# A change to a kernel

A Trainium2 kernel in Tile. Each change is traced through the code before it is run; then its result is given, and at the end why.

## The inputs

From the reference program:

~~~python
D_MODEL = 1024
BATCH = 1
SEQ = 1024
DEPTH = 1
HEAD_DIM = 64
D_MIX = D_MODEL
A_WIDTH = D_MIX // 4
A_HEADS = A_WIDTH // HEAD_DIM
B_WIDTH = D_MIX // 2
B_HEADS = B_WIDTH // HEAD_DIM
B_KV_HEADS = B_HEADS // 4
B_GROUP = B_HEADS // B_KV_HEADS
WINDOW = 128
C_WIDTH = D_MIX // 4
C_HEADS = C_WIDTH // HEAD_DIM
CHUNK = 64
D_FF = (11 * D_MODEL) // 4
CONV_WIDTH = 3
PLE_DIM = 256
ROPE_THETA = 10000.0
EPS = 1e-6
PART_SIZES = [A_WIDTH, A_WIDTH, A_WIDTH, A_WIDTH,
              B_WIDTH, B_KV_HEADS * HEAD_DIM, B_KV_HEADS * HEAD_DIM,
              C_WIDTH, C_WIDTH, C_WIDTH, C_WIDTH]
D_IN = int(sum(PART_SIZES))
SPLITS = [int(v) for v in np.cumsum(PART_SIZES)[:-1]]
kernel_name = "hybrid_hgrn2_swa_retention_trunk"
_drawn_inputs = setup_inputs
def setup_inputs(seed: int = 0) -> dict:
    key = jax.random.key(seed)
    ks = jax.random.split(key, 20)
    nrm = lambda k, shape, scale: jax.random.normal(k, shape, jnp.float32) * scale
    x = nrm(ks[0], (BATCH, SEQ, D_MODEL), 1.0)
    p = nrm(ks[1], (DEPTH, BATCH, SEQ, PLE_DIM), 1.0)
    offset = jax.random.randint(ks[2], (BATCH, 1), 0, 4096, dtype=jnp.int32)
    positions = (offset + jnp.arange(SEQ, dtype=jnp.int32)[None, :]).astype(jnp.int32)
    return {
        "x": x,
        "p": p,
        "positions": positions,
        "attn_norm": 1.0 + nrm(ks[3], (DEPTH, D_MODEL), 0.02),
        "w_in": nrm(ks[4], (DEPTH, D_MODEL, D_IN), D_MODEL ** -0.5),
        "hgrn_lb": nrm(ks[5], (DEPTH, A_WIDTH), 0.5),
        "hgrn_gnorm": 1.0 + nrm(ks[6], (DEPTH, A_WIDTH), 0.02),
        "attn_sinks": nrm(ks[7], (DEPTH, B_HEADS), 1.0),
        "w_out": nrm(ks[8], (DEPTH, D_MIX, D_MODEL), 0.5 * D_MIX ** -0.5),
        "ffn_norm": 1.0 + nrm(ks[9], (DEPTH, D_MODEL), 0.02),
        "w_gate": nrm(ks[10], (DEPTH, D_MODEL, D_FF), D_MODEL ** -0.5),
        "w_up": nrm(ks[11], (DEPTH, D_MODEL, D_FF), D_MODEL ** -0.5),
        "conv_w": nrm(ks[12], (DEPTH, CONV_WIDTH, D_FF), CONV_WIDTH ** -0.5),
        "conv_b": nrm(ks[13], (DEPTH, D_FF), 0.02),
        "w_down": nrm(ks[14], (DEPTH, D_FF, D_MODEL), 0.5 * D_FF ** -0.5),
        "ple_norm": 1.0 + nrm(ks[15], (DEPTH, D_MODEL), 0.02),
        "w_ple_gate": nrm(ks[16], (DEPTH, D_MODEL, D_MODEL), D_MODEL ** -0.5),
        "w_ple_proj": nrm(ks[17], (DEPTH, PLE_DIM, D_MODEL), 0.5 * PLE_DIM ** -0.5),
        "final_norm": 1.0 + nrm(ks[18], (D_MODEL,), 0.02),
    }
def setup_inputs(seed=0):
    import zlib
    import numpy as np
    out = dict(_drawn_inputs(seed))
    spreads = {}
    factors = {'attn_norm': 6.364,
     'hgrn_gnorm': 8.0,
     'attn_sinks': 200.0,
     'ffn_norm': 6.621,
     'conv_b': 21.901,
     'ple_norm': 200.0,
     'final_norm': 24.334,
     'p': 3.026,
     'w_ple_gate': 4.531,
     'w_ple_proj': 3.029}
    for name, (base, spread) in spreads.items():
        noise = np.random.default_rng([zlib.crc32(name.encode()), seed]).standard_normal(out[name].shape)
        drawn = base * np.exp(spread * noise) if base else spread * noise
        out[name] = __import__('jax').numpy.asarray(drawn.astype(out[name].dtype))
    for name, factor in factors.items():
        out[name] = (out[name] * factor).astype(out[name].dtype)
    return out
~~~

## The kernel

This version passes the check below. Parts that the changes do not touch are left out, as marked.

~~~python
import functools
from contextlib import ExitStack
import numpy as np
import concourse.bass as bass
import concourse.tile as tile
from concourse import mybir
from concourse._compat import with_exitstack
F32 = mybir.dt.float32
F32R = mybir.dt.float32r
I32 = mybir.dt.int32
U8 = mybir.dt.uint8
AF = mybir.ActivationFunctionType
ALU = mybir.AluOpType
AX = mybir.AxisListType
PSUM = bass.MemoryType.PSUM
P = 128
T = 1024
D = 1024
KD = D // P
NC = T // P
NF = 22
EPS = 1e-6
# ... lines 23 to 30 stand in the diff
LATE = ("bq1", "bq2", "bq3", "cg0", "cg1")
C_G1, C_G2, C_G3, C_G4 = 0, 8, 16, 24
C_CW, C_CB, C_GN, C_LB = 32, 32 + 66, 32 + 88, 32 + 90
N_SM = 32 + 92
TWO_PI = 2.0 * np.pi
def _parts():
    parts, rest = [], TWO_PI
    for _ in range(3):
        m, e = np.frexp(rest)
        p = np.ldexp(np.round(m * 256.0), int(e) - 8)
        parts.append(float(p))
        rest -= p
    parts.append(float(np.float32(rest)))
    return parts
PI_PARTS = _parts()
MAGIC = float(1.5 * 2**23)
PI_IN = float(np.nextafter(np.float32(np.pi), np.float32(0)))
DBG = []
@with_exitstack
def trunk(ctx: ExitStack, tc: tile.TileContext, a, out, dbg):
    nc = tc.nc
    V, S, G, TE = nc.vector, nc.scalar, nc.gpsimd, nc.tensor
    cp = ctx.enter_context(tc.tile_pool(name="const", bufs=1))
    big = ctx.enter_context(tc.tile_pool(name="big", bufs=16))
    wp = ctx.enter_context(tc.tile_pool(name="wp", bufs=2))
# ... lines 56 to 59 left out
    def pg(name):
        return ps.tile([P, H2], F32, tag="g", bufs=3, name=name)
    def b1(name):
        return ps.tile([P, H2], F32, tag="b1", bufs=5, name=name)
    def half(h):
        return slice(h * H2, (h + 1) * H2)
    def chunk(c):
        return slice(c * P, (c + 1) * P)
    def split_w(raw, shape, name, e=V):
        hi = wp.tile(shape, F32R, tag="whi", bufs=2, name=f"wh_{name}")
        S.copy(hi, raw)
        lo = wp.tile(shape, F32R, tag="wlo", bufs=2, name=f"wl_{name}")
        e.tensor_tensor(out=lo, in0=raw, in1=hi.bitcast(F32), op=ALU.subtract)
        return hi, lo
    def load_w(src, nk, name, n=P, e=V):
        with tc.high_priority(offset=3000):
            raw = wp.tile([P, nk, n], F32, tag="wraw", bufs=1, name=f"wr_{name}")
            nc.sync.dma_start(raw, src)
            return split_w(raw, [P, nk, n], name, e)
    def mm3(o, wh, wl, xh, xl, first, last, on=False):
        TE.matmul(o, wh, xh, start=first, stop=False, skip_group_check=on)
        TE.matmul(o, wh, xl, start=False, stop=False, skip_group_check=on)
        TE.matmul(o, wl, xh, start=False, stop=last, skip_group_check=on)
    ident = cp.tile([P, P], F32, name="ident")
    small = cp.tile([P, N_SM], F32, name="small")
    ones = cp.tile([P, 2], F32, name="ones")
    rs1 = cp.tile([P, T], F32, tag="rs", bufs=1, name="rs1")
    G.memset(ones, 1.0)
    def col(i):
        return small[:, i:i + 1]
    def rsqrt(y, v, n, pool):
        h = pool.tile([P, n], F32, tag="rq_h", bufs=2, name="rq_h")
        t = pool.tile([P, n], F32, tag="rq_t", bufs=2, name="rq_t")
        V.tensor_scalar(out=t.bitcast(I32), in0=v.bitcast(I32), scalar1=1, scalar2=None,
                        op0=ALU.logical_shift_right)
        V.tensor_scalar(out=y.bitcast(I32), in0=t.bitcast(I32), scalar1=-1.0, scalar2=float(0x5F3759DF),
                        op0=ALU.mult, op1=ALU.add)
        V.tensor_scalar(out=h, in0=v, scalar1=-0.5, scalar2=None, op0=ALU.mult)
        for _ in range(3):
            V.tensor_tensor(out=t, in0=y, in1=y, op=ALU.mult)
            V.tensor_tensor(out=t, in0=t, in1=h, op=ALU.mult)
            V.scalar_tensor_tensor(out=y, in0=t, scalar=1.5, in1=y, op0=ALU.add, op1=ALU.mult)
    def rms_sum(acc, cols, name, rest=None):
        n = (cols.stop - cols.start) // P
        pt = b1(f"ss_{name}")
        for c in range(n):
            ac = slice(cols.start + c * P, cols.start + (c + 1) * P)
# ... lines 107 to 109 left out
        v = cp.tile([P, 8], F32, tag="rb_v", bufs=2, name=f"rb_v{name}")
        y = cp.tile([P, 8], F32, tag="rb_y", bufs=2, name=f"rb_y{name}")
        V.tensor_scalar(out=v[:, :n], in0=pt[:, :n], scalar1=1.0 / D, scalar2=EPS, op0=ALU.mult, op1=ALU.add)
        rsqrt(y[:, :n], v[:, :n], n, cp)
        return y[:, :n]
    def rms_spread(y, name):
        pb = b1(f"rb_{name}")
# ... lines 117 to 120 left out
    def rms_bc(acc, rs, cols, name, rest=None):
        y = rms_sum(acc, cols, name, rest)
        n = y.shape[-1]
        for c0 in range(0, n, 4):
            m = min(4, n - c0)
            pb = rms_spread(y[:, c0:c0 + m], name)
            if rs is None:
                return pb
            S.copy(rs[:, cols.start + c0 * P:cols.start + (c0 + m) * P], pb)
# ... lines 130 to 140 left out
    xh, xl = [], []
    acc = ap.tile([P, T], F32, tag="zq", bufs=2, name="acc1")
    first = [[(pg if n * 2 + h < 3 else b1)(f"z_{FT[n]}{h}") for h in range(2)] for n in range(NS)]
    S.copy(ones[:, 1:2], ones[:, 0:1])
    idle = ap.tile([P, H2], F32, tag="st", bufs=2, name="idle")
    V.memset(idle, 0.0)
    pt = b1("idle")
# ... lines 148 to 150 left out
    with tc.high_priority(offset=100000):
        xs = [ap.tile([P, T], F32, tag="zg", bufs=4, name=f"x{k}") for k in range(4)]
        xs += [ap.tile([P, T], F32, tag=t, bufs=1, name=f"x{4 + k}") for k, t in enumerate(("ob", "zo"))]
        both = ap.tile([P, 2, T], F32, tag="ob2", bufs=1, name="x67")
        xs += [both[:, k, :] for k in range(2)]
        for k in range(KD):
            x = xs[k]
            hi = big.tile([P, T], F32R, tag="big", name=f"xh{k}")
            lo = big.tile([P, T], F32R, tag="big", name=f"xl{k}")
            if k % 2 == 0:
                raw = ap.tile([P, 2, NS * P], F32, tag=("s0", "s1", "kt", "zt")[k // 2], bufs=1, name=f"wr_s{k}")
                nc.sync.dma_start(raw, a["w_first"][k // 2])
            for h in range(2):
                nc.sync.dma_start(x[:, half(h)], a["xT"][k][:, half(h)])
            if k % 2 == 0:
                wh, wl = split_w(raw, [P, 2, NS * P], f"s{k}")
            for h in range(2):
                S.mul(hi[:, half(h)], x[:, half(h)], col(C_G1 + k))
                V.scalar_tensor_tensor(out=lo[:, half(h)], in0=x[:, half(h)], scalar=col(C_G1 + k),
                                       in1=hi[:, half(h)].bitcast(F32), op0=ALU.mult, op1=ALU.subtract)
            if k == 0:
                S.square(acc, x)
            else:
                sq = ap.tile([P, T], F32, tag="zv", bufs=2, name=f"sq{k}")
                S.square(sq, x)
                V.tensor_tensor(out=acc, in0=acc, in1=sq, op=ALU.add)
            xh.append(hi)
            xl.append(lo)
            for n in range(NS):
                for h in range(2):
                    w = slice(n * P, n * P + P)
                    mm3(first[n][h], wh[:, k % 2, w], wl[:, k % 2, w], hi[:, half(h)], lo[:, half(h)],
                        k == 0, k == KD - 1)
# ... lines 184 to 188 left out
    G.tensor_copy(lmask, lm32)
    S.dma_start(sink, a["sinks"].to_broadcast([P, 8]))
    V.tensor_scalar(out=nsink, in0=sink, scalar1=-1.0, scalar2=None, op0=ALU.mult)
    def project(name, post):
        wh, wl = load_w(a["w_in"][FT.index(name) - NS], KD, name, e=G if name in LATE else V)
        os = [pg(f"z_{name}{h}") for h in range(2)]
        steps = [(h, k) for h in range(2) for k in range(KD)]
        if name == FT[-1]:
            steps = [(h, k) for k in range(KD) for h in range(2)]
        for n, (h, k) in enumerate(steps):
            mm3(os[h], wh[:, k, :], wl[:, k, :], xh[k][:, half(h)], xl[k][:, half(h)], k == 0, k == KD - 1)
            if n % 4 == 3 and n < 2 * KD - 1:
                yield 2.6
        post(os)
# ... lines 203 to 222 left out
    def zt(name, tag, bufs):
        return ap.tile([P, T], F32, tag=tag, bufs=bufs, name=name)
# ... lines 225 to 228 left out
    def transposed(src, name, evac):
        for h in range(2):
            pt = b1(f"{name}{h}")
            for c in range(4):
                TE.transpose(pt[:, chunk(c)], src[:, chunk(h * 4 + c)], ident)
            evac(h, pt.rearrange("p (c d) -> p c d", c=4))
    def token_major(src, name, tag, bufs):
        t = ap.tile([P, NC, P], F32, tag=tag, bufs=bufs, name=name)
        transposed(src, "t" + name, lambda h, pt: S.copy(t[:, h * 4:h * 4 + 4, :], pt))
# ... lines 238 to 244 left out
    def head_out(po, dst):
        pv = po.rearrange("p (c d) -> p c d", c=NC)
        sq = ap.tile([P, NC, 64], F32, tag="kt", bufs=1, name="hsq")
        S.square(sq, pv)
        v = ap.tile([P, NC], F32, tag="hv", bufs=2, name="hv")
        y = ap.tile([P, NC], F32, tag="hy", bufs=2, name="hy")
        V.tensor_reduce(out=v, in_=sq, axis=AX.X, op=ALU.add)
        V.tensor_scalar(out=v, in0=v, scalar1=1.0 / 64, scalar2=EPS, op0=ALU.mult, op1=ALU.add)
        rsqrt(y, v, NC, ap)
        V.tensor_tensor(out=dst.rearrange("p c (e d) -> p (c e) d", e=2), in0=pv,
                        in1=y[:, :, None].to_broadcast([P, NC, 64]), op=ALU.mult)
    def states(kt, vt, decay, name):
        st = ap.tile([P, NC, 2, 64], F32, tag="st", bufs=2, name=f"st{name}")
        for hd in range(2):
            G.memset(st[hd * 64:hd * 64 + 64, :, 1 - hd, :], 0.0)
        yield st
        for c0 in (0, 4):
            n = min(4, NC - 1 - c0)
            pu = b1(f"u{name}")
            for c in range(n):
                TE.matmul(pu[:, chunk(c)], kt[:, c0 + c, :], vt[:, c0 + c, :], start=True, stop=True)
            for c in range(c0, c0 + n):
                for hd in range(2):
                    r = slice(hd * 64, hd * 64 + 64)
# ... lines 269 to 271 left out
                    else:
                        V.scalar_tensor_tensor(out=st[r, c + 1, hd, :], in0=st[r, c, hd, :], scalar=decay(hd, c),
                                               in1=u, op0=ALU.mult, op1=ALU.add)
            yield 0.9
    def mixed(zo, sT, kt, vt, q, decay, name):
        steps = states(kt, vt, decay, name)
        st = next(steps)
        yield from steps
        for h in range(2):
            po = b1(f"po{name}{h}")
            for c in range(h * 4, h * 4 + 4):
# ... lines 283 to 285 left out
                for hd in range(2):
                    r = slice(hd * 64, hd * 64 + 64)
# ... lines 288 to 290 left out
    def split(src, gain, name, e=V, parts=1):
        hi, lo = [big.tile([P, T], F32R, tag="big", name=x + name) for x in "hl"]
        for i in range(parts):
            c = slice(i * T // parts, (i + 1) * T // parts)
            if gain is None:
                S.copy(hi[:, c], src[:, c])
                e.tensor_tensor(out=lo[:, c], in0=src[:, c], in1=hi[:, c].bitcast(F32), op=ALU.subtract)
            else:
                S.mul(hi[:, c], src[:, c], gain)
                V.scalar_tensor_tensor(out=lo[:, c], in0=src[:, c], scalar=gain, in1=hi[:, c].bitcast(F32),
                                       op0=ALU.mult, op1=ALU.subtract)
        return hi, lo
# ... lines 303 to 314 left out
    V.tensor_tensor(out=lbt, in0=small[:, C_LB:C_LB + 2], in1=small[:, C_LB:C_LB + 2], op=ALU.subtract)
    S.activation(lbt, lbt, AF.Exp)
    V.reciprocal(oml, lbt)
    V.tensor_tensor(out=lbt, in0=lbt, in1=oml, op=ALU.mult)
    V.tensor_tensor(out=lbt, in0=lbt, in1=lbt, op=ALU.subtract)
    V.tensor_scalar(out=oml, in0=lbt, scalar1=-1.0, scalar2=1.0, op0=ALU.mult, op1=ALU.add)
    def hgrn_f(j, of):
# ... lines 322 to 324 left out
        S.activation(k, f, AF.Sigmoid, scale=-1.0)
        S.activation(f, f, AF.Sigmoid)
        V.tensor_scalar(out=k, in0=k, scalar1=oml[:, j:j + 1], scalar2=None, op0=ALU.mult)
        V.tensor_scalar(out=f, in0=f, scalar1=oml[:, j:j + 1], scalar2=lbt[:, j:j + 1], op0=ALU.mult, op1=ALU.add)
        return f, k
    def hgrn_q(j, o):
        q = ap.tile([P, 2, 2, H2], F32, tag=("qs", "ob2")[j], bufs=1, name=f"q{j}")
        for hd in range(2):
            r = slice(hd * 64, hd * 64 + 64)
            G.memset(q[r, :, 1 - hd, :], 0.0)
        for h in range(2):
            for hd in range(2):
                r = slice(hd * 64, hd * 64 + 64)
                V.tensor_tensor(out=q[r, h, hd, :], in0=o[h][r], in1=rs1[r, half(h)], op=ALU.mult)
        return q
    def hgrn(j, zo, f, q, k, v):
# ... lines 341 to 344 left out
        def diagonal(h):
            for hd in range(2):
                r = slice(hd * 64, hd * 64 + 64)
                pt = b1(f"l{j}d{h}{hd}")
# ... lines 349 to 354 left out
        def level(n, h):
            m = LEVELS[n]
            keys = 64 if m == 64 else P
            pt = b1(f"l{j}{n}{h}")
# ... lines 359 to 370 left out
        for h in range(2):
            diagonal(h)
            qv = q[:, h, :, :]
            V.tensor_tensor(out=qv, in0=qv, in1=f[:, None, half(h)].to_broadcast([P, 2, H2]), op=ALU.mult)
            yield 1.75
        fm, off = f, 0
        for n, m in enumerate(LEVELS):
            nb = H2 // (2 * m)
# ... lines 379 to 395 left out
        for hd in range(2):
            r = slice(hd * 64, hd * 64 + 64)
            S.copy(qp[r].rearrange("p (h t) -> p h t", h=2), q[r, :, hd, :])
        yield from mixed(zo, sT, kt, vt, qp, lambda hd, c: fm[hd * 64:hd * 64 + 64, c:c + 1], f"a{j}")
    cosT = ap.tile([P, T], F32, name="cosT")
    sinT = ap.tile([P, T], F32, name="sinT")
    def rope_tables():
# ... lines 403 to 405 left out
        S.dma_start(pi.bitcast(I32), a["pos"].to_broadcast([P, T]))
        V.tensor_copy(ang, pi.bitcast(I32))
        yield
        V.tensor_scalar(out=ang, in0=ang, scalar1=rope[:, 0:1], scalar2=None, op0=ALU.mult)
        V.tensor_scalar(out=n, in0=ang, scalar1=float(1.0 / TWO_PI), scalar2=MAGIC, op0=ALU.mult, op1=ALU.add)
        yield
        V.tensor_scalar(out=n, in0=n, scalar1=MAGIC, scalar2=None, op0=ALU.subtract)
        for c in PI_PARTS:
            V.scalar_tensor_tensor(out=ang, in0=n, scalar=-c, in1=ang, op0=ALU.mult, op1=ALU.add)
            yield
        V.tensor_scalar(out=ang, in0=ang, scalar1=PI_IN, scalar2=-PI_IN, op0=ALU.min, op1=ALU.max)
        S.activation(sinT, ang, AF.Sin, scale=rope[:, 1:2])
        yield
        S.activation(n, ang, AF.Abs)
        V.tensor_scalar(out=n, in0=n, scalar1=-1.0, scalar2=float(np.pi / 2), op0=ALU.mult, op1=ALU.add)
# ... lines 421 to 431 left out
    def roped(o, name, tag, bufs):
# ... lines 433 to 439 left out
        (G if name in LATE else V).tensor_tensor(out=t, in0=t, in1=sinT, op=ALU.mult)
        V.tensor_tensor(out=z, in0=z, in1=t, op=ALU.add)
        return z
    def retention(j, zo, k, q, v):
# ... lines 444 to 449 left out
        for h in range(2):
            for hd in range(2):
                r = slice(hd * 64, hd * 64 + 64)
                pt = b1(f"sc{j}{h}{hd}")
# ... lines 454 to 461 left out
        V.tensor_tensor(out=qv, in0=qv, in1=qdec[:, j:j + 1, :].to_broadcast([P, NC, P]), op=ALU.mult)
# ... lines 463 to 467 left out
    def window(k, vt, heads):
        ks2, kl2 = k
        vd = ap.tile([P, NC, P], F32, tag="kt", bufs=1, name="vd")
        V.tensor_tensor(out=vd[:, :NC - 1, :], in0=vt[:, :NC - 1, :], in1=vt[:, 1:, :], op=ALU.subtract)
        todo = [(i, hd, n0) for i in range(4) for hd in range(2) for n0 in range(0, NC, 2)]
        live = {}
        def first(i, hd, n0):
# ... lines 475 to 481 left out
            pt = b1(f"sb{i}{hd}{n0}")
# ... lines 483 to 485 left out
            for n in (n0, n0 + 1):
                ks = slice((n - 1) * P, (n + 1) * P) if n else slice(0, P)
# ... lines 488 to 490 left out
            u0 = 0 if n0 else 1
            if not n0:
                V.tensor_tensor(out=sm[:, 0, :], in0=sm[:, 0, :], in1=wmask, op=ALU.add)
            V.copy_predicated(sm[:, u0:, :], lmask[:, 0:1, :].to_broadcast([P, 2 - u0, P]), pv[:, u0:, 0, :])
# ... lines 495 to 503 left out
        def second(i, hd, n0, pr):
            tp = b1(f"tb{i}{hd}{n0}")
# ... lines 506 to 512 left out
        def third(i, hd, n0, pT):
            r = slice(hd * 64, hd * 64 + 64)
            if n0 == 0:
                live["po"] = b1(f"pob{i}{hd}")
# ... lines 517 to 523 left out
            if n0 == NC - 2:
# ... lines 525 to 528 left out
                V.tensor_tensor(out=den, in0=den, in1=es, op=ALU.add)
# ... lines 530 to 533 left out
        for x in range(len(todo) + 2):
            if x < len(todo):
                prs[x] = first(*todo[x])
# ... lines 537 to 542 left out
    def window_out(i, zo):
        hi = big.tile([P, T], F32R, tag="big", name=f"hmb{i}")
        lo = big.tile([P, T], F32R, tag="big", name=f"lmb{i}")
        def evac(h, pt):
            pt = pt.rearrange("p c d -> p (c d)")
            S.copy(hi[:, half(h)], pt)
            V.tensor_tensor(out=lo[:, half(h)], in0=pt, in1=hi[:, half(h)].bitcast(F32), op=ALU.subtract)
        transposed(zo.rearrange("p c d -> p (c d)"), f"mb{i}", evac)
        dump(f"mixb{i}", hi)
        return hi, lo
    with tc.high_priority(offset=100000):
        rms_bc(acc, rs1, slice(0, T), "x")
    got = {}
    def keep(name, fn):
        def post(o):
            got[name] = fn(o)
# ... lines 559 to 573 left out
    def mix_tile(name, z, gate, gain):
        mix[name] = gated(z, got[gate], gain, name)
        yield 0.9
    v = plain(first[2], "ai0", "zt", 1)
    f, k = hgrn_f(0, first[0])
    q = hgrn_q(0, first[1])
# ... lines 580 to 583 left out
    f, k = got["af1"]
    za = z
    z = out_tile("oa1")
    mixed_in(hgrn(1, z, f, got["aq1"], k, got["ai1"]),
# ... lines 588 to 590 left out
    mixed_in(retention(0, zc[0], got["ck0"], got["cq0"], got["cv0"]),
             tiles_of(rot("ck1", "zk"), mix_tile("a1", z, "ag1", gain(1)), rot("cq1", "zq"), value("cv1")), 1, 5.0)
    mixed_in(retention(1, zc[1], got["ck1"], got["cq1"], got["cv1"]),
             tiles_of(rot("bk", "zk"), value("bv"), rot("bq0", "zq")), 1)
    vb = token_major(got["bv"], "vb", "zv", 2)
    kl2 = [ap.tile([P, T], F32R, tag="st", bufs=2, name=f"kl{hd}") for hd in range(2)]
    ks2 = [ap.tile([P, T], F32R, tag=f"s{hd}", bufs=1, name=f"kh{hd}") for hd in range(2)]
    for hd in range(2):
        r = slice(hd * 64, hd * 64 + 64)
        for x in (0, 64):
            S.copy(ks2[hd][x:x + 64], got["bk"][r])
        for x in (0, 64):
            V.tensor_tensor(out=kl2[hd][x:x + 64], in0=got["bk"][r], in1=ks2[hd][r].bitcast(F32), op=ALU.subtract)
    zb = [None] * 4
    def heads(i):
        q = []
        qs = ap.tile([P, 2, T], F32R, tag="qs", bufs=1, name=f"qs{i}")
        for hd in range(2):
            r = slice(hd * 64, hd * 64 + 64)
            o = slice(64 - hd * 64, P - hd * 64)
            t = qs[:, hd, :]
            S.copy(t[r], got[f"bq{i}"][r])
            V.tensor_tensor(out=t[o], in0=got[f"bq{i}"][r], in1=t[r].bitcast(F32), op=ALU.subtract)
            q.append(t)
        if i == 1:
            both = ap.tile([P, 2, NC, P], F32, tag="ob2", bufs=1, name="ob12")
            zb[1:3] = [both[:, x, :, :] for x in range(2)]
        elif i != 2:
            zb[i] = ap.tile([P, NC, P], F32, tag="zt" if i else "ob", bufs=1, name=f"ob{i}")
        return q, zb[i]
    mixed_in(window((ks2, kl2), vb, heads),
             tiles_of(rot("bq1", "zq"), rot("bq2", "zq"), rot("bq3", "zq"), gates("cg0"), gates("cg1")), 0.82, 8.0)
    mh = [split(mix[n], None, n, G) for n in ("a0", "a1")]
    mh += [window_out(i, zb[i]) for i in range(4)]
    mh += [split(gated(zc[j], got[f"cg{j}"], None, f"c{j}"), None, f"c{j}") for j in range(2)]
# ... lines 626 to 632 stand in the diff
        if tag in ("wraw", "whi", "wlo"):
            return wp.tile(list(shape), dt, tag=tag, bufs=1 if tag == "wraw" else 2, name=name)
        return fp.tile(list(shape), dt, tag=tag, bufs=BUFS[tag], name=name)
    def two(tile_):
        return tile_.rearrange("p (a t) -> p a t", a=2)
    def hl(hi, lo, src, e=V):
        S.copy(hi, src)
        e.tensor_tensor(out=lo, in0=src, in1=hi.bitcast(F32), op=ALU.subtract)
    def sum_squares(acc, src, first, cols=slice(0, T), tag="us", e=G):
        if first:
            S.square(acc[:, cols], src[:, cols])
        else:
            sq = f4(tag, "sq2")
            S.square(sq[:, cols], src[:, cols])
# ... lines 647 to 653 stand in the diff
    pT = []
    wpp = []
    def load_raw(src, name, n):
        with tc.high_priority(offset=3000):
            raw = f4("wraw" if n < 3 else ("w4", "w5", "wraw")[n % 3], f"wr_{name}", (P, KD, P))
            nc.sync.dma_start(raw, src)
            return split_w(raw, [P, KD, P], name)
    def out_tile_half(d, h):
        wh, wl = load_raw(a["w_out"][d], f"wo{d}{h}", 8 * h + d)
        c = half(h)
        nc.sync.dma_start(r[d][:, c], a["xT"][d][:, c])
        o = pg(f"o{d}{h}")
        for k in range(KD):
            mm3(o, wh[:, k, :], wl[:, k, :], mh[k][0][:, c], mh[k][1][:, c], k == 0, k == KD - 1)
        V.tensor_tensor(out=r[d][:, c], in0=o, in1=r[d][:, c], op=ALU.add)
        G.dma_start(r_dram[d][:, c], r[d][:, c])
        sum_squares(acc2, r[d], d == 0, c, tag="ws", e=G if d < KD - 2 else V)
    def norm(d, h, rs):
        c = half(h)
        V.scalar_tensor_tensor(out=r[d][:, c], in0=r[d][:, c], scalar=col(C_G2 + d), in1=rs, op0=ALU.mult, op1=ALU.mult)
    def first_halves(rs):
        for j in range(4):
            t = f4("hx", f"b1{j}", (P, 2, 2, H2), F32R)
            for i in range(2):
                norm(j + 4 * i, 0, rs)
                hl(t[:, 0, i, :], t[:, 1, i, :], r[j + 4 * i][:, half(0)])
                B[1 + i][j] = (t[:, 0, i, :], t[:, 1, i, :])
    def load_p():
        for h in range(2):
            raw = f4(("gs", "cv")[h], f"p{h}", (P, 2, H2))
            nc.sync.dma_start(raw, a["pT"][:, :, half(h)])
            t = f4("hx", f"pT{h}", (P, 2, 2, H2), F32R)
            hl(t[:, 0], t[:, 1], raw)
            pT.append(t)
    for d in range(KD):
        out_tile_half(d, 0)
    for d in range(KD):
# ... lines 691 to 699 left out
    for n, (h, i, d) in enumerate((h, i, d) for h in range(2) for i in range(2) for d in range(4)):
        hi, lo = wpp[i]
        o = pg(f"pp{n}")
        for k in range(2):
            mm3(o, hi[:, d, k, :], lo[:, d, k, :], pT[h][:, 0, k, :], pT[h][:, 1, k, :], k == 0, k == 1)
        if d % 2 == 0:
            st = f4(("gs", "cv", "us")[n // 2 % 3], f"pst{n}", (P, 2, H2))
        S.copy(st[:, d % 2, :], o)
        if d % 2:
            G.dma_start(pp_dram[h][i * 4 + d - 1:i * 4 + d + 1].rearrange("d p t -> p d t"), st)
        if n == 1:
            with tc.high_priority(offset=100):
                y = rms_sum(acc2, half(1), "r1")
        if n == 3:
            with tc.high_priority(offset=5):
                rs2 = rms_spread(y, "r1")
    def form(n, j, src, tag):
        t = f4(tag, f"b{n}{j}", (P, 2, H2), F32R)
        hl(t[:, 0], t[:, 1], src)
        B[n][j] = (t[:, 0], t[:, 1])
    def minus(out, x, y):
        V.tensor_tensor(out=out, in0=x, in1=y, op=ALU.subtract)
    def weights_up_1(f):
        g = f4("ws" if f == 2 else "w5" if f > 2 and f % 2 else "wraw", f"wg{f}")
        nc.sync.dma_start(g.rearrange("p (k c) -> p k c", k=KD), a["w_gu"][f, 0])
        hi, lo = [f4(t, f"{t}g{f}", dt=F32R) for t in ("whi", "wlo")]
        hl(hi, lo, g)
        return g, {n + 1: (hi[:, half(n)], lo[:, half(n)]) for n in range(2)}
    def weights_up_2(f, g, A):
        u = f4("ws", f"wu{f}")
        nc.sync.dma_start(u.rearrange("p (k c) -> p k c", k=KD), a["w_gu"][f, 1])
        def put(src, ns, hi, lo):
# ... lines 732 to 749 stand in the diff
            self.bank = {}
        def prod(self, n):
            to = {2: "a", 5: "d", 3: "d"}.get(n, "b")
            first = to not in self.bank
            if first:
                self.bank[to] = (pg if to == "a" else b1)(f"g{to}{self.f}")
            wh, wl = [x.rearrange("p (k c) -> p k c", k=4) for x in self.A[n]]
            for k in range(4):
                xh, xl = B[n][k]
                mm3(self.bank[to], wh[:, k, :], wl[:, k, :], xh, xl, first and k == 0, k == 3, not first)
        def early(self):
            self.prod(1)
            self.prod(2)
        def rest(self):
            f, bank = self.f, self.bank
            gs, cv, us = [f4(t, f"{t}{f}") for t in ("gs", "cv", "us")]
            g0, g1 = [gs[:, half(i)] for i in range(2)]
            u0, u1 = [us[:, half(i)] for i in range(2)]
            def w(j):
                return col(C_CW + 3 * f + j)
            def copy(out, to):
                S.copy(out, bank[to])
            def plus(out, to):
                V.tensor_tensor(out=out, in0=bank[to], in1=out, op=ALU.add)
            def conv():
                S.activation(cv, gs, AF.Identity, bias=col(C_CB + f), scale=w(2))
                V.scalar_tensor_tensor(out=cv[:, 1:], in0=gs[:, :T - 1], scalar=w(1), in1=cv[:, 1:],
                                       op0=ALU.mult, op1=ALU.add)
                V.scalar_tensor_tensor(out=cv[:, 2:], in0=gs[:, :T - 2], scalar=w(0), in1=cv[:, 2:],
                                       op0=ALU.mult, op1=ALU.add)
                S.activation(cv, cv, AF.Gelu_apprx_tanh)
# ... lines 781 to 783 left out
            if f == 0:
                self.prod(5)
                copy(u1, "d")
# ... lines 787 to 792 left out
                plus(u1, "b")
            else:
                if f > 2:
                    s1 = fp.tile([P, H2], F32, tag="s1", bufs=1, name=f"s1{f}")
                    self.prod(1)
                    copy(s1, "b")
                    self.prod(5)
                    copy(u1, "d")
                self.prod(6)
                copy(g1, "b")
                if f > 2:
                    self.prod(2)
                    V.tensor_tensor(out=g0, in0=bank["a"], in1=s1, op=ALU.add)
                else:
                    self.prod(5)
                    copy(u1, "d")
                self.prod(7)
                plus(u1, "b")
                self.prod(3)
                plus(g1, "d")
                conv()
# ... lines 814 to 820 stand in the diff
        raw, A0 = weights_up_1(0)
        weights_up_2(0, raw, A0)
    for j in range(4):
        norm(j, 1, rs2)
        minus(lft[j], rgt[j], lft[j])
        form(5, j, lft[j], "big")
    with tc.high_priority(offset=3000):
        raw, A1 = weights_up_1(1)
        raw2, A2 = weights_up_1(2)
    for j in range(4):
        norm(j + 4, 1, rs2)
        form(3, j, rgt[j + 4], "big")
    for j in range(4):
        minus(lft[j], rgt[j + 4], lft[j])
        form(6, j, lft[j], "big")
    for j in range(4):
        minus(rgt[j], rgt[j + 4], rgt[j])
        form(7, j, rgt[j], "big")
    for j in range(4):
        minus(lft[j + 4], lft[j + 4], lft[j])
        form(4, j, lft[j + 4], "r")
    units = [Unit(0, A0), Unit(1, A1), Unit(2, A2)]
    for x in units:
        x.early()
    weights_up_2(1, raw, A1)
    units[0].rest()
    units[1].rest()
    with tc.high_priority(offset=150):
        weights_up_2(2, raw2, A2)
    units[2].rest()
    for f in range(3, NF):
# ... lines 852 to 948 stand in the diff
        c = slice(t0, t1)
        w = t1 - t0
        ogs, pts = [], []
        def gate_in(d):
            t = f4("big", f"pt{d}{n}")[:, :w]
            V.tensor_tensor(out=t, in0=ogs[d], in1=rs3[:, c], op=ALU.mult)
            S.activation(t, t, AF.Sigmoid)
            V.tensor_tensor(out=t, in0=pts[d // 2][:, d % 2, :], in1=t, op=ALU.mult)
            V.tensor_tensor(out=r[d][:, c], in0=r[d][:, c], in1=t, op=ALU.add)
            if d < KD - 1:
                sum_squares(acc4[0], r[d], d == 0, c, "ws", V)
            else:
                V.tensor_tensor(out=t, in0=r[d][:, c], in1=r[d][:, c], op=ALU.mult)
                last_sq.append(t)
            S.mul(r[d][:, c], r[d][:, c], col(C_G4 + d))
        for d in range(KD):
            if d % 2 == 0:
                with tc.high_priority(offset=200):
                    t = f4("hx", f"ppt{d}{n}", (P, 2, w))
                    h = t0 // H2
                    G.dma_start(t, pp_dram[h][d:d + 2, :, t0 - h * H2:t1 - h * H2].rearrange("d p t -> p d t"))
                    pts.append(t)
            g0, g1 = wpg[d]
            og = pg(f"pg{d}{n}")[:, :w]
            for k in range(KD):
# ... lines 974 to 981 stand in the diff
                gate_in(d - 1)
        gate_in(KD - 1)
    def finish(n, t0, t1):
        c = slice(t0, t1)
        w = t1 - t0
        pb = rms_bc(acc4[0][:, c], None, slice(0, w), f"f{n}", last_sq[n])
        for d in range(0, KD, 2):
            V.tensor_tensor(out=r2[d // 2][:, :, c], in0=r2[d // 2][:, :, c],
                            in1=pb[:, None, :].to_broadcast([P, 2, w]), op=ALU.mult)
            nc.sync.dma_start(out[d:d + 2, :, c].rearrange("d p t -> p d t"), r2[d // 2][:, :, c])
    last_sq = []
    before = None
    for n, (t0, t1) in enumerate(PIECES):
        embed(n, t0, t1, before)
        before = functools.partial(finish, n, t0, t1)
    before()
INV_FREQ = [float.fromhex(s) for s in (
    "0x1.0p+0 0x1.7ff222p-1 0x1.1feb34p-1 0x1.afd136p-2 0x1.43d136p-2 0x1.e5a846p-3 0x1.6c310ep-3 0x1.111aeep-3 "
# ... lines 1000 to 1003 left out
def constants():
# ... lines 1005 to 1007 left out
    for n, m in enumerate(LEVELS):
# ... lines 1009 to 1027 left out
def columns():
    base = dict(aq=0, af=256, ai=512, ag=768, bq=1024, bk=1536, bv=1664, cq=1792, ck=2048, cv=2304, cg=2560)
# ... lines 1030 to 1043 left out
def tiles(w):
    k, n = w.shape
    return w.reshape(k // P, P, n // P, P).transpose(2, 1, 0, 3)
def pairs(w):
    k, n = w.shape
    return w.reshape(k // (2 * P), 2, P, n).transpose(0, 2, 1, 3)
def cols(v):
    return v.reshape(-1, P).T
def layout(x, p, positions, attn_norm, w_in, hgrn_lb, hgrn_gnorm, attn_sinks, w_out, ffn_norm, w_gate, w_up, conv_w,
           conv_b, w_down, ple_norm, w_ple_gate, w_ple_proj, final_norm):
    cw = conv_w[0].reshape(3, NF, P).transpose(2, 1, 0).reshape(P, 3 * NF)
    a = {
        "xT": x[0].T.reshape(KD, P, T),
        "pT": p[0, 0].T.reshape(2, P, T).transpose(1, 0, 2),
        "pos": positions.reshape(1, T),
        "w_in": tiles(w_in[0][:, columns()])[NS:],
        "w_first": pairs(w_in[0][:, columns()[:NS * P]]),
        "w_out": tiles(w_out[0][mix_rows()]),
        "w_gu": np.stack([tiles(w_gate[0]), tiles(w_up[0])], 1),
        "w_pg": tiles(w_ple_gate[0]),
        "w_pp": tiles(w_ple_proj[0]).reshape(2, 4, P, 2, P).transpose(0, 2, 1, 3, 4).reshape(2, P, 8, P),
        "sinks": attn_sinks.reshape(1, 8),
# ... lines 1066 to 1075 stand in the diff
    import concourse.bacc as _bacc
    from concourse.bass_utils import run_bass_kernel_spmd as _run
    nc = _bacc.Bacc("TRN2", target_bir_lowering=False, num_devices=1)
    arrays = layout(**{n: np.asarray(v) for n, v in inputs.items()})
    aps = {n: nc.dram_tensor(n, v.shape, mybir.dt.from_np(v.dtype), kind="ExternalInput").ap()
           for n, v in arrays.items()}
    out = nc.dram_tensor("out", (KD, P, T), F32, kind="ExternalOutput").ap()
    dbg = {n: nc.dram_tensor("dbg_" + n, s, F32, kind="ExternalOutput").ap() for n, s in DBG}
    with tile.TileContext(nc) as tc:
        trunk(tc, aps, out, dbg)
    r = _run(nc, [arrays], core_ids=[0])
    y = r.results[0]["out"]
    return np.ascontiguousarray(y.reshape(D, T).T).reshape(1, T, D)
~~~

## The check

Each version is built for the chip and then run in the instruction-level simulator with its race detector on. The run must end, and the outputs must be finite and agree with the reference within bounds. A version can fail by a data race, a semaphore race, a deadlock, NaN or inf, wrong values, a read of memory that it has not written, or a refusal by the build. The simulator fills memory that was never written with NaN and refuses most reads of bytes that still belong to an earlier tile. Tile gives a tile its slot at its first write; tiles of one tag take their slots in the order in which the code first writes them, while other ready work may be reordered; a deadlock over slots is found when the kernel is built. The race detector takes semaphore waits and drains, with what follows from them, as order. Queue order serves between TensorE's matmuls and transposes, except in the row-tile case below; on another engine it does not order a compute instruction's write after an earlier compute instruction's read, whatever the distance. It also counts as data races, when nothing orders them, two engines on one PSUM bank and 32-partition quadrant, reads included; two matmuls from different row tiles of one tiling mode into one bank and quadrant; and two Pool instructions in which different Q7 cores both read or both write the same 16 partitions, the cores being counted from each operand's start partition. A wait on an engine's compute instruction covers its earlier compute instructions. Most reads of SBUF or PSUM bytes last written under another tensor's name are refused, padding included.

## Change 1, to the kernel above

~~~diff
--- before.py
+++ after.py
@@ -23,8 +23,8 @@
 H2 = 512
 LEVELS = (1, 2, 4, 8, 16, 32, 64)
 PIECES = ((0, 512), (512, 768), (768, 1024))
-NR, NE = 12, 3
-NK = NF - NR - NE
+NJ = NF // 2
+DOWN = (1, 2, 6, 5, 7, 3, 4)
 FT = ["af0", "aq0", "ai0", "af1", "aq1", "ai1", "ag0", "ck0", "cq0", "cv0", "ag1", "ck1", "cq1", "cv1",
       "bk", "bv", "bq0", "bq1", "bq2", "bq3", "cg0", "cg1"]
 NS = 3
@@ -626,7 +626,7 @@
     att.__exit__(None, None, None)
     fp = ctx.enter_context(tc.tile_pool(name="ffn", bufs=1))
     dp = ctx.enter_context(tc.tile_pool(name="spill", bufs=1, space=bass.MemoryType.DRAM))
-    BUFS = {"hx": 6, "r": 8, "gs": 1, "cv": 1, "us": 1, "w4": 1, "w5": 1, "ws": 4}
+    BUFS = {"hx": 6, "r": 8, "gs": 1, "cv": 1, "us": 2, "w4": 1, "w5": 1, "ws": 3}
     def f4(tag, name, shape=(P, T), dt=F32):
         if tag == "big":
             return big.tile(list(shape), dt, tag="big", name=name)
@@ -647,7 +647,11 @@
             e.tensor_tensor(out=acc[:, cols], in0=acc[:, cols], in1=sq[:, cols], op=ALU.add)
     r_dram = [dp.tile([P, T], F32, name=f"rd{d}") for d in range(KD)]
     pp_dram = [dp.tile([KD, P, H2], F32, name=f"ppd{h}") for h in range(2)]
-    h3_dram = [dp.tile([P, T], F32, name=f"h3d{f}") for f in range(NF)]
+    he_dram = [dp.tile([P, H2], F32, name=f"hed{j}") for j in range(NJ)]
+    ho_dram = [dp.tile([P, T], F32, name=f"hod{j}") for j in range(NJ)]
+    ta_dram = [dp.tile([P, T], F32, name=f"tad{j}") for j in range(NJ)]
+    tb_dram = [dp.tile([P, T], F32, name=f"tbd{j}") for j in range(NJ)]
+    s_dram = [dp.tile([4, P, H2], F32, name=f"sd{j}") for j in range(NJ)]
     B = {n: [None] * 4 for n in range(1, 8)}
     acc2 = f4("ws", "acc2")
     r = [f4("r", f"r{d}") for d in range(KD)]
@@ -732,18 +736,16 @@
             hl(hi, lo, src)
             for i, n in enumerate(ns):
                 A[n] = (hi[:, half(i)], lo[:, half(i)])
-        s = f4("ws", f"s13{f}")
+        s = f4("ws", f"s12{f}")
         V.tensor_tensor(out=s[:, half(0)], in0=u[:, half(0)], in1=u[:, half(1)], op=ALU.add)
-        minus(s[:, half(1)], g[:, half(0)], u[:, half(0)])
-        z = f4("ws", f"s24{f}")
-        minus(z[:, half(0)], s[:, half(0)], g[:, half(0)])
-        minus(z[:, half(1)], g[:, half(1)], z[:, half(0)])
-        t = f4("hx", f"f13{f}", (P, 2, T), F32R)
-        put(s, (5, 7), t[:, 0], t[:, 1])
-        put(z, (6, 3), *[f4(t, f"{c}f24{f}", dt=F32R) for c, t in zip("hl", ("r", "r") if f else ("ws", "w5"))])
+        minus(u[:, half(0)], g[:, half(0)], u[:, half(0)])
+        minus(s[:, half(1)], s[:, half(0)], g[:, half(0)])
+        t = f4("hx", f"f12{f}", (P, 2, T), F32R)
+        put(s, (5, 6), t[:, 0], t[:, 1])
+        minus(g[:, half(1)], g[:, half(1)], s[:, half(1)])
+        put(u, (7, 4), *[f4(t, f"{c}f34{f}", dt=F32R) for c, t in zip("hl", ("r", "r") if f else ("us", "w5"))])
         t = f4("w4", f"f4{f}", dt=F32R)
-        hl(t[:, half(0)], t[:, half(1)], u[:, half(1)])
-        A[4] = (t[:, half(0)], t[:, half(1)])
+        put(g[:, half(1)], (3,), t[:, half(0)], t[:, half(1)])
     class Unit:
         def __init__(self, f, A):
             self.f, self.A = f, A
@@ -814,7 +816,31 @@
             self.prod(4)
             V.tensor_tensor(out=u0, in0=bank["b"], in1=cv[:, half(0)], op=ALU.mult)
             V.tensor_tensor(out=u1, in0=u1, in1=cv[:, half(1)], op=ALU.mult)
-            G.dma_start(h3_dram[f], us)
+            j = f // 2
+            if f % 2 == 0:
+                G.dma_start(he_dram[j], u1)
+                even.append(us)
+                return
+            G.dma_start(ho_dram[j], us)
+            e0, e1 = [even[j][:, half(i)] for i in range(2)]
+            t1, t2 = [cv[:, half(i)] for i in range(2)]
+            minus(t1, e0, e1)
+            minus(t2, u0, t1)
+            G.dma_start(ta_dram[j], cv)
+            minus(e0, u0, e0)
+            minus(e1, u1, t2)
+            G.dma_start(tb_dram[j], even[j])
+    def sums_down(n):
+        j, c = n // 2, slice(n % 2 * 256, n % 2 * 256 + 256)
+        t = cp.tile([P, 4, 256], F32, tag="rs", bufs=1, name=f"sd{n}")
+        G.dma_start(t, a["w_dn"][j][:, :, c].rearrange("b p c -> p b c"))
+        a11, a12, a21, a22 = [t[:, i, :] for i in range(4)]
+        V.tensor_tensor(out=a22, in0=a21, in1=a22, op=ALU.add)
+        minus(a21, a11, a21)
+        minus(a11, a22, a11)
+        minus(a12, a12, a11)
+        G.dma_start(s_dram[j][:, :, c].rearrange("b p c -> p b c"), t)
+    even = []
     lft = [t[:, half(0)] for t in r]
     rgt = [t[:, half(1)] for t in r]
     with tc.high_priority(offset=3000):
@@ -852,97 +878,100 @@
         with tc.high_priority(offset=3000):
             raw, A = weights_up_1(f)
             weights_up_2(f, raw, A)
+        sums_down(f - 3)
         Unit(f, A).rest()
-    def h3_parts(f, again, hi, lo):
-        with tc.high_priority(offset=600 if again else 250):
-            raw = f4("ws", f"h3r{f}{again}")
-            (G if again else nc.sync).dma_start(raw, h3_dram[f])
-            hl(hi, lo, raw)
-        return hi, lo
-    def weights_down(src, n, name):
-        with tc.high_priority(offset=400):
-            raw, hi, lo = [f4(t, f"wd{name}{t}", (P, n, P), dt)
-                           for t, dt in (("wraw", F32), ("whi", F32R), ("wlo", F32R))]
-            nc.sync.dma_start(raw, src)
-            hl(hi, lo, raw)
-        return hi, lo
-    def down(o, w, i, x, h, first, last):
-        mm3(o, w[0][:, i, :], w[1][:, i, :], x[0][:, half(h)], x[1][:, half(h)], first, last)
-    def streamed(f, again):
-        return h3_parts(f, again, *[f4("r", f"{c}3{f}{again}", dt=F32R) for c in "hl"])
-    def kept(f):
-        if f == NF - 1 or f == NF - 2:
-            t = f4("hx", f"h3{f}", (P, 2, T), F32R)
-            return h3_parts(f, 0, t[:, 0], t[:, 1])
-        return h3_parts(f, 0, *[f4("big", f"{c}3{f}", dt=F32R) for c in "hl"])
-    def banks(p):
-        return [[(pg if d * 2 + h < 3 else b1)(f"d{p}{d}{h}") for h in range(2)] for d in range(4)]
+    for n in range(NF - 3, NF):
+        sums_down(n)
+    steps = [(i, j) for i in DOWN for j in range(NJ)]
+    raws = {}
+    def operands(i, j):
+        w = a["w_dn"][j]
+        x = {1: w[0], 2: w[1], 4: w[3], 6: s_dram[j][0], 3: s_dram[j][1], 7: s_dram[j][2], 5: s_dram[j][3]}[i]
+        y = {1: he_dram[j], 2: ho_dram[j][:, half(1)], 3: ho_dram[j][:, half(0)], 5: ta_dram[j][:, half(0)],
+             6: ta_dram[j][:, half(1)], 7: tb_dram[j][:, half(0)], 4: tb_dram[j][:, half(1)]}[i]
+        return x, y
+    def parts(g):
+        with tc.high_priority(offset=300):
+            if g % 2 == 0:
+                raws[g // 2] = f4("hx", f"hr{g}", (P, 4, H2))
+                for x in range(4 * (g // 2), min(len(steps), 4 * (g // 2) + 4)):
+                    nc.sync.dma_start(raws[g // 2][:, x % 4, :], operands(*steps[x])[1])
+            n = min(2, len(steps) - 2 * g)
+            rw = f4("ws" if g % 2 else "wraw", f"wdr{g}", (P, 2, H2))
+            for x in range(n):
+                nc.sync.dma_start(rw[:, x, :], operands(*steps[2 * g + x])[0])
+            got = []
+            for raw, tags in ((rw, ("whi", "wlo")), (raws[g // 2][:, g % 2 * 2:g % 2 * 2 + 2, :], ("big", "big"))):
+                hi, lo = [f4(t, f"{c}{t}d{g}", (P, 2, H2), F32R) for c, t in zip("hl", tags)]
+                hl(hi[:, :n], lo[:, :n], raw[:, :n])
+                got.append((hi, lo))
+        return got
     r = [None] * KD
     r2 = []
+    gs3 = {}
     acc3 = []
-    gs3 = {}
+    TAGS3 = [("r", "r")] * 4 + [("gs", "cv"), ("us", "us"), ("w4", "w5"), ("big", "big")]
     def residual(i):
         t = f4("hx", f"rr{i}", (P, 2, T))
         for d in (2 * i, 2 * i + 1):
             r[d] = t[:, d % 2, :]
             nc.sync.dma_start(r[d], r_dram[d])
         r2.append(t)
-    def add_in(d, os):
-        for h in range(2):
-            V.tensor_tensor(out=r[d][:, half(h)], in0=os[h], in1=r[d][:, half(h)], op=ALU.add)
-        if d == 0:
+    def done(d, h):
+        c = half(h)
+        if not acc3:
             acc3.append(f4("ws", "acc3"))
-        sum_squares(acc3[0], r[d], d == 0, tag="ws", e=G if d < KD - 2 else V)
-    def split3(d, tags):
-        hi, lo = [f4(t, f"{c}p{d}", dt=F32R) for t, c in zip(tags, "hl")]
-        for c in [half(0), half(1)] if d == KD - 1 else [slice(0, T)]:
-            S.mul(hi[:, c], r[d][:, c], col(C_G3 + d))
-            V.scalar_tensor_tensor(out=lo[:, c], in0=r[d][:, c], scalar=col(C_G3 + d), in1=hi[:, c].bitcast(F32),
-                                   op0=ALU.mult, op1=ALU.subtract)
-        gs3[d] = (hi, lo)
+        if d == (0 if h else 4):
+            S.square(acc3[0][:, c], r[d][:, c])
+        else:
+            sq = fp.tile([P, H2], F32, tag="s1", bufs=1, name=f"sq{d}{h}")
+            S.square(sq, r[d][:, c])
+            V.tensor_tensor(out=acc3[0][:, c], in0=acc3[0][:, c], in1=sq, op=ALU.add)
+        if d not in gs3:
+            gs3[d] = [f4(t, f"{c}p{d}", dt=F32R) for t, c in zip(TAGS3[d], "hl")]
+        hi, lo = gs3[d]
+        S.mul(hi[:, c], r[d][:, c], col(C_G3 + d))
+        V.scalar_tensor_tensor(out=lo[:, c], in0=r[d][:, c], scalar=col(C_G3 + d), in1=hi[:, c].bitcast(F32),
+                               op0=ALU.mult, op1=ALU.subtract)
     wpg = {}
     def gate_weights(d):
-        with tc.high_priority(offset=500):
-            raw = f4("ws" if d < 3 or d % 2 else "wraw", f"wpg{d}")
+        with tc.high_priority(offset=300 if d > 2 else 0):
+            raw = f4("us" if d < 3 else "ws" if d % 2 else "wraw", f"wpg{d}")
             nc.sync.dma_start(raw.rearrange("p (k c) -> p k c", k=KD), a["w_pg"][d])
             tags = ("whi", "wlo") if d in (3, 4) else ("big", "big")
             hi, lo = [f4(t, f"{c}pg{d}", dt=F32R) for t, c in zip(tags, "hl")]
             hl(hi, lo, raw)
             wpg[d] = [x.rearrange("p (k c) -> p k c", k=KD) for x in (hi, lo)]
-    os = banks(0)
-    h3 = {}
-    for f in range(NF):
-        x = streamed(f, 0) if f < NR else kept(f)
-        h3[f] = x
-        w = weights_down(a["w_dn0"][f], 4, f"a{f}")
-        if f == NF - 4:
-            for i in range(2):
-                residual(i)
+    TO = {1: (0, 1), 6: (0, 0), 7: (4, 0), 4: (4, 1), 2: (0, 1), 5: (4, 0), 3: (0, 0)}
+    DONE = {2: (0, 1), 7: (4, 0), 3: (0, 0), 4: (4, 1)}
+    got = {}
+    bank = {}
+    for n, (i, j) in enumerate(steps):
+        if n % 2 == 0:
+            got[n // 2] = parts(n // 2)
+        if n == 4:
+            for x in range(4):
+                residual(x)
+        (wh, wl), (xh, xl) = got[n // 2]
+        to = "y" if i in (2, 5, 3) else "x"
+        new = i in (1, 2, 5)
+        if new and j == 0:
+            bank[to] = [(pg if (d < 2 if to == "y" else d == 0) else b1)(f"d{i}{d}") for d in range(4)]
         for d in range(4):
-            for h in range(2):
-                down(os[d][h], w, d, x, h, f == 0, f == NF - 1)
-    for d in range(4):
-        add_in(d, os[d])
-    os = banks(1)
-    for n, f in enumerate([*range(NR, NR + NE), *range(NR)]):
-        x = streamed(f, 1) if f < NR else h3[f]
-        w = weights_down(a["w_dn1"][f], 4, f"b{f}")
-        for d in range(4):
-            for h in range(2):
-                down(os[d][h], w, d, x, h, n == 0, False)
-    for d in range(4):
-        split3(d, ("r", "r"))
-    for i in range(2, 4):
-        residual(i)
-    for d in range(4):
-        w = weights_down(a["w_dn2"][d], NK, f"c{d}")
-        for x in (d,) if d < 3 else range(3, KD):
-            gate_weights(x)
-        for h in range(2):
-            for i in range(NK):
-                down(os[d][h], w, i, h3[NR + NE + i], h, False, i == NK - 1)
-        add_in(4 + d, os[d])
-        split3(4 + d, (("gs", "cv"), ("us", "w4"), ("w5", "ws"), ("big", "big"))[d])
+            mm3(bank[to][d], wh[:, n % 2, d * P:d * P + P], wl[:, n % 2, d * P:d * P + P], xh[:, n % 2, :],
+                xl[:, n % 2, :], new and j == 0, j == NJ - 1, not new)
+        if j == NJ - 1:
+            d0, h = TO[i]
+            for d in range(4):
+                V.tensor_tensor(out=r[d0 + d][:, half(h)], in0=bank[to][d], in1=r[d0 + d][:, half(h)], op=ALU.add)
+            if i in DONE:
+                d0, h = DONE[i]
+                for d in range(4):
+                    done(d0 + d, h)
+            if i in (2, 6, 5):
+                gate_weights((2, 6, 5).index(i))
+    for d in range(3, KD):
+        gate_weights(d)
     rs3 = cp.tile([P, T], F32, tag="rs", bufs=1, name="rs3")
     acc4 = []
     def embed(n, t0, t1, before):
@@ -974,8 +1003,10 @@
                 mm3(og, g0[:, k, :], g1[:, k, :], gs3[k][0][:, c], gs3[k][1][:, c], k == 0, k == KD - 1)
             ogs.append(og)
             if n == 0 and d == 0:
-                rms_bc(acc3[0], rs3, slice(0, T), "p")
+                rms_bc(acc3[0], rs3, half(0), "p0")
                 acc4.append(f4("ws", "acc4"))
+            if n == 0 and d == 4:
+                rms_bc(acc3[0], rs3, half(1), "p1")
             if n and d == 1:
                 before()
             if d:
@@ -1066,10 +1097,7 @@
         "small": np.concatenate([cols(attn_norm[0]), cols(ffn_norm[0]), cols(ple_norm[0]), cols(final_norm), cw,
                                  cols(conv_b[0]), cols(hgrn_gnorm[0]), cols(hgrn_lb[0])], 1),
     }
-    wd = w_down[0].reshape(NF, P, KD, P)
-    for i in range(2):
-        a[f"w_dn{i}"] = wd[:NF - NK if i else NF, :, 4 * i:4 * i + 4, :]
-    a["w_dn2"] = wd[NF - NK:, :, 4:, :].transpose(2, 1, 0, 3)
+    a["w_dn"] = w_down[0].reshape(NJ, 2, P, 2, H2).transpose(0, 3, 1, 2, 4).reshape(NJ, 4, P, H2)
     a.update(constants())
     return {n: np.ascontiguousarray(v) for n, v in a.items()}
 def kernel(**inputs):
~~~

### Trace

1. Hunks, in order.
 - Constants: `NJ = 11` and `DOWN` replace `NR`, `NE`, `NK`.
 - `BUFS`: `us` 1 to 2, `ws` 4 to 3.
 - DRAM: `h3_dram` becomes `he_dram`, `ho_dram`, `ta_dram`, `tb_dram`, `s_dram`.
 - `weights_up_2`: sums are formed in place in `u` and `g`; new tags are used for unit 0.
 - `Unit.rest`: spills sums of pairs of units; `sums_down` forms weight sums in tag `rs`.
 - Down projection: seven products over 11 pairs, PSUM sets `x` and `y`, new `parts` and `done`, a changed `gate_weights`.
 - `embed`: `rs3` is filled in two halves.
 - `layout`: one `w_dn`.

2. Space. `us` grows by 4 KiB and `ws` shrinks by 4 KiB. `hr` is (P,4,512) fp32 = 8 KiB, equal to the largest of the other `hx` tiles. `sd` is 4*256*4 = 4096 bytes, equal to `rs1`. `wdr` and its halves are 4 KiB. `sq` in `s1` is 2 KiB, as `s1{f}` was. Net growth is zero.

3. Does `weights_up_2` still give the seven left factors? Old: 5=u0+u1, 7=g0-u0, 6=(5)-g0, 3=g1-(6), 4=u1. New: s0=u0+u1; u0 becomes g0-u0 after that add has read it; s1=s0-g0; g1 becomes g1-s1. `put(s, (5, 6))`, `put(u, (7, 4))` and `put(g[:, half(1)], (3,), ...)` give the same assignments. In the last, `hi` is 512 wide and `half(0)` of it is 0:512, in bounds. A[1] and A[2] were taken from `g` by `hl(hi, lo, g)` before `g` changes. Same values.

4. Can `ws` with three slots lock? Order of first writes: wu0, s12_0, wg2, wu1, s12_1, wu2, s12_2. wu0 leaves after its put into `us`/`w5`, s12_0 after its put into `hx` (pT's slot, free after the pp loop). Then wg2, wu1, s12_1 fill three. wu1 leaves into two `r` slots (four b4 tiles plus h1, l1, h2, l2 = 8), s12_1 into the second pT slot. wu2 and s12_2 follow. wg2 waits for `w4`, held by unit 1's A[3], which needs only unit 0's release of `w4`. No edge points back. Before that `acc2` plus one rotating `sq2` fit in three. The lines that build `wpp` are left out, so their tags cannot be checked here.

5. Can `us` with two slots lock? Order: pst tiles, hf34_0, us0, us1, us2. hf34_0 and us0 fill both. Unit 0's prod(7) and prod(4) release hf34_0; us1 takes that slot while `even[0]` holds the other. Unit 1 then finishes its spills, down to `G.dma_start(tb_dram[j], even[j])`, and us2 takes a slot from us0/us1. Middle trip f=12, 13: us12 waits for a slot from us10/us11, both released by unit 11's spills. Last: us20, us21, then raw wpg0. It moves forward each time.

6. Spilled sums. For a pair, e0, e1 are the even unit's halves and u0, u1 the odd one's. `he`=e1, `ho`=(u0,u1), t1=e0-e1, t2=u0-t1, e0 becomes u0-e0, e1 becomes u1-t2. The DMA of `he_dram` reads e1 in us before it is overwritten; the overwrite is on the same named tile, so Tile orders it. t1 and t2 overwrite `cv` only after both multiplies have read it. `even` grows in order 0, 2, 4, so `even[j]` is the right one.

7. Weight sums. `w_dn[j]` has index 2*dhalf+parity: w0=A11, w1=A12, w2=A21, w3=A22. `sums_down` gives slot 3=S1=A21+A22, slot 2=S3=A11-A21, slot 0=S2=S1-A11, slot 1=S4=A12-S2, each old value read before it is overwritten. Calls: f-3 gives 0..18, then 19..21, total 22 = 2*NJ; both 256-column pieces exist for each j.

8. Is the algebra right? The columns are swapped: B'11=e1, B'12=e0, B'21=u1, B'22=u0. T1=e0-e1, T2=u0-T1, T3=u0-e0, and tb half 1 = u1-T2 = -T4. Operands: 1=A11*e1, 2=A12*u1, 6=S2*T2, 5=S1*T1, 7=S3*T3, 3=S4*u0, 4=A22*(-T4). Set x runs P1, P1+P6=U2, U2+P7=U3, U3-P4. Set y runs P2, then fresh P5, P5+P3. `TO` gives:
 - (0,1) = P1+P2
 - (0,0) = U2 + P5+P3
 - (4,0) = P5+U3
 - (4,1) = U3-P4

 In swapped columns these are C'11, C'12, C'22, C'21. All four match.

9. PSUM. x takes one `g` and three `b1`; y takes two `g` and two `b1`: 3 and 5 exactly. Unit 21's banks leave first. Fresh y at i=5 needs P2's adds, which need only `r`. Does x keep accumulating after a read? Start is set only at `new and j == 0`; the Trainium skill's PSUM page says VectorE accesses leave `has_written` alone and a `first_mm` in that bank clears it. No other group sits in those banks. `not new` skips the group check on reopened groups, as `prod` does with `not first`.

10. `parts` trips. Steps = 77. g=0: raws[0] gets steps 0..3. g=1 reads slots 2:4. g=37 uses raws[18], steps 74, 75. g=38: min(77,80) loads only step 76 in slot 0; n=1, and `raw[:, :n]` reads just that. No unwritten slot is read.

11. `hx`: hr0, hr2, then rr0..3 at n=4, then hr4. Four rr plus two hr make six; hr4 takes hr0's slot after steps 0..3. `rr` waits for B[1] and B[2], which end with unit 21. `embed` later has two slots for `ppt`, one used per pair. No cycle.

12. `done`. `acc3` half 1 is first written at d=0 after product 2, half 0 at d=4 after product 7; products 3 and 4 add the rest. Each comes after its block's final add: (0,1) after 2, (4,0) after 5 and 7, (0,0) after 6 and 3. `gs3`: 8 `r`; gs/cv; two `us`, after the three wpg raws have left that tag; w4/w5; two `big`. All free once the units end. `big`: wpg 0,1,2,5,6,7 take 12, gs3[7] 2, leaving two for `pt`, of which `last_sq` holds one.

13. `whi`: g37, g38, wpg3, wpg4 in two slots: fine. `ws` in `embed`: acc3, acc4, one sq2. `rms_bc(..., half(1), "p1")` at d=4 needs `b1`, `rs3` and the small `rb_v`, `rb_y`, `rq_h` and `rq_t` tiles of `cp`, so acc3 is released. Piece 0 reads rs3 0:512, written at d=0; pieces 1 and 2 read the second half, written at d=4 of piece 0.

14. Engine rules. No new Pool compute appears. V adds take one PSUM input. DRAM sources have contiguous rows; the `b p c -> p b c` view steps partitions on dim 0 in SBUF. DRAM spill reads follow their writes through Tile's tracking of named tiles. Rounding grows by a few differences over near-fp32 splits, which looks small.

15. Weighing. No fault emerged. The riskiest access is `even[j]` held across two units in a two-slot tag beside hf34_0; `self.prod(4)` of unit 0 frees that slot and `tb_dram`'s DMA frees the other. Left over are the unseen `wpp` tags against `ws`=3, and the error bound. The forecast is a pass.

Verdict before the run: it passes the check (chance of passing: 82 in 100).

### Result

The version passed the check. It also gave the right result on a Trainium2 chip.

## Why change 1 passed

A near version deadlocked:

~~~text
DeadlockException: Deadlock detected!
Tile hr32_8830 (needed by I-8831, InstDMACopy from kernel.py::898) is waiting for a slot of tag 'hx' of pool 'ffn' (bufs=6); all of that tag's slots are held by hr28_8680, hr30_8755, rr0_7610, rr1_7613, rr2_7616, rr3_7619.
Tile wdr32_8835 (needed by I-8836, InstDMACopy from kernel.py::902) is waiting for a slot of tag 'wraw' of pool 'wp' (bufs=1); all of that tag's slots are held by wdr30_8760.
Tile wpg2_8662 (needed by I-8663, InstDMACopy from kernel.py::940) is waiting for a slot of tag 'us' of pool 'ffn' (bufs=2); all of that tag's slots are held by hp5_8644, lp5_8645.
[cut]
~~~

From that version to this one:

~~~diff
--- before.py
+++ after.py
@@ -969,6 +969,6 @@
                 for d in range(4):
                     done(d0 + d, h)
-            if i in (6, 5, 7):
-                gate_weights((6, 5, 7).index(i))
+            if i in (2, 6, 5):
+                gate_weights((2, 6, 5).index(i))
     for d in range(3, KD):
         gate_weights(d)
~~~

The place most likely to break is tag `us`, which has two slots. `TAGS3` gives it to both halves of `gs3[5]`, and `gate_weights` puts the raw tiles of `wpg0` to `wpg2` there.

By `DOWN` and `DONE`, `done(5, 0)` first writes `hp5` and `lp5` after product 7. Both then stay live until the matmuls of `embed`, which also need the weights made from `wpg2`. In the passing version `if i in (2, 6, 5)` writes all three raws before product 7. Each leaves once its `hl` has read it.

The near version called `gate_weights(2)` at product 7, below the `done` loop. Its message shows `wpg2` waiting for `us`, held by `hp5` and `lp5`, which closes the cycle.

The call stood after step 54, so the `big` tiles of `wpg2` come in code order before those of g=28. That order likely held back the `big` splits of g=28 onward, so `hr28` and `hr30` stayed unreleased and `hr32` waited. The matmuls of g=28 then could not free `whi` and `wlo`, so the weight split of g=30 likely stalled, with `wdr30` unreleased and `wdr32` waiting. The message is cut and does not print these links.

The deciding rule, that tiles of one tag are first written in code order, comes from the check's text; the holders come from the message.

The trace in hindsight. The decisive step is 12, with "two `us`, after the three wpg raws have left that tag". It gives the true order but neither quotes `if i in (2, 6, 5)` nor names the cycle a later call would close. Step 15 then ranks `even[j]` as the riskiest access, whereas the near version broke on the clash of `wpg2` with `gs3[5]`.

Recounted: 77 steps, a last group with one step, 3 `g` and 5 `b1` banks, 12 plus 2 plus 2 `big` slots.

The result settles the doubts left by step 4 (unseen `wpp` tags against three `ws` slots) and step 14 (rounding, judged by guess) for this check. The separate chip run also gave the right result.

To carry over. When short-lived raw tiles share a tag with operands that live into the next phase, list the first writes in code order and check that the last raw tile comes before the operands that fill the tag, above all where the later phase needs both.
